# A change to a kernel

A Trainium2 kernel in raw Bass. Each change is traced through the code before it is run; then its result is given, and at the end why.

## The inputs

From the reference program:

~~~python
D_MODEL = 1024
BATCH = 1
SEQ = 256
DEPTH = 1
DEC_BATCH = 1
DEC_SEQ = 64
PAST_LEN = 256
CHUNK = 64
EPS = 1e-6
MLSTM_HEADS = 4
MLSTM_HEAD_DIM = D_MODEL // MLSTM_HEADS
MLSTM_WIDTH = MLSTM_HEADS * MLSTM_HEAD_DIM
CONV_W = 4
GMLP_GROUPS = 4
GMLP_WIDTH = D_MODEL
GMLP_GROUP_DIM = GMLP_WIDTH // GMLP_GROUPS
GMLP_CHUNK = 128
N_MEM = 256
MEM_HEADS = 4
MEM_HEAD_DIM = D_MODEL // MEM_HEADS
MEM_WIDTH = MEM_HEADS * MEM_HEAD_DIM
N_BRANCH = 3
N_GROUPS = 4
EXPERTS_PER_GROUP = 8
N_EXPERTS = N_GROUPS * EXPERTS_PER_GROUP
TOP_K = 2
D_EXPERT = 256
IN_COLS = 4 * MLSTM_WIDTH + 2 * MLSTM_HEADS + 2 * GMLP_WIDTH + MEM_WIDTH + N_BRANCH * D_MODEL
kernel_name = "hybrid_mlstm_gmlp_memattn_hmoe_step"
~~~

The reference program's inputs, by name, type and shape:

~~~text
x_prompt: float32 [1, 256, 1024]
x_sample: float32 [1, 64, 1024]
mem_prompt: float32 [1, 256, 1024]
cache_mem_k: float32 [1, 1, 256, 4, 256]
cache_mem_v: float32 [1, 1, 256, 4, 256]
state_mlstm_C: float32 [1, 1, 4, 256, 256]
state_mlstm_n: float32 [1, 1, 4, 256]
state_mlstm_m: float32 [1, 1, 4]
state_mlstm_conv: float32 [1, 1, 3, 2048]
norm_mix_g: float32 [1, 1024]
w_in: float32 [1, 1024, 10248]
mlstm_i_b: float32 [1, 4]
mlstm_f_b: float32 [1, 4]
mlstm_conv_w: float32 [1, 4, 2048]
mlstm_conv_b: float32 [1, 2048]
mlstm_norm_g: float32 [1, 1024]
gmlp_norm_g: float32 [1, 1024]
gmlp_norm_b: float32 [1, 1024]
gmlp_w_s: float32 [1, 4, 128, 128]
gmlp_b_s: float32 [1, 4, 128]
mem_norm_g: float32 [1, 1024]
w_mem_k: float32 [1, 1024, 1024]
w_mem_v: float32 [1, 1024, 1024]
w_br_mlstm: float32 [1, 1024, 1024]
w_br_gmlp: float32 [1, 1024, 1024]
w_br_mem: float32 [1, 1024, 1024]
w_out: float32 [1, 1024, 1024]
norm_moe_g: float32 [1, 1024]
w_router_group: float32 [1, 1024, 4]
b_router_group: float32 [1, 4]
w_router_expert: float32 [1, 1024, 32]
b_router_expert: float32 [1, 32]
w_exp_gate: float32 [1, 32, 1024, 256]
w_exp_up: float32 [1, 32, 1024, 256]
w_exp_down: float32 [1, 32, 256, 1024]
norm_final_g: float32 [1024]
~~~

## The kernel

This version passes the check below. Parts that the changes do not touch are left out, as marked.

~~~python
import numpy as np
from contextlib import ExitStack
import concourse.bass as bass
from concourse import mybir
FP32 = mybir.dt.float32
FP32R = mybir.dt.float32r
I32 = mybir.dt.int32
U32 = mybir.dt.uint32
ALU = mybir.AluOpType
ACT = mybir.ActivationFunctionType
AX = mybir.AxisListType
D = 1024
KC = D // 128
TP, TS = 256, 64
T = TP + TS
TILES = [(0, 128), (128, 128), (256, 64)]
H, HD = 4, 256
CW = 4
NMEM = 256
G, EPG, DE = 4, 8, 256
E = G * EPG
EPS = 1e-6
QSCALE = HD ** -0.5
RING = 2
UW = 2048
RAWW = (CW - 1) + TP + (CW - 1) + TS
SRAW = CW - 1 + TP
CONVW = RAWW - (CW - 1)
WTW = TP + 128 + TS
SLOTS = 128
LEVELS = -(-T // SLOTS)
NS = 6
STREAM = []
# ... lines 34 to 38 left out
NU = len(STREAM)
AT = {what: u for u, what in enumerate(STREAM)}
NQ = 2 * KC
QK0, V0, O0, I0, F0, U0, GV0, MQ0, GATE0 = 0, 2048, 3072, 4096, 4100, 4104, 5128, 6152, 7176
P_MIX, P_MEM, P_MOE, P_HN, P_CW, P_CB, P_ALL = 0, 8, 16, 24, 32, 96, 112
def make_steps():
    units, steps = [], []
    def step(kind, *args, ring="ms", eng="D", **kw):
        steps.append(dict(kind=kind, args=args, ring=ring, eng=eng, **kw))
    def unit(*what):
        units.append(what)
        return len(units) - 1
# ... lines 51 to 83 left out
        n = unit("w_in", QK0 + u * 256)
        for c in (2 * u, 2 * u + 1):
            step("qk", c, ring="pj", eng="A", unit=n, last=c % 2 == 1)
            f, h = events.pop(0)
            f(h)
    step("attention_done", ring=None, eng=None)
    for u in range(4):
        n = unit("w_in", V0 + u * 256)
        for i in range(3):
            step("v", u, i, ring="pj", eng="A", unit=n, last=i == 2)
        if u == 1:
            step("cvT", 0, eng="A")
            step("cvT", 1, eng="A")
    kt = lambda h: (step("kt", h, 0), step("kt", h, 1))
    ss = lambda h: (step("ss", h),)
    num = lambda h: tuple(step("num", h, i) for i in range(3))
    c1 = lambda h: (step("c1", h, 0, 0, eng="A"), step("c1", h, 0, 1, eng="A"), step("c1", h, 1, 0), step("c1", h, 1, 1))
    events = [(kt, 0), (ss, 0), (ss, 1), (num, 0), (c1, 0), (kt, 1), (ss, 2), (num, 1), (c1, 1), (kt, 2), (ss, 3),
              (num, 2), (c1, 2), (kt, 3), (num, 3), (c1, 3)]
    def event():
        if events:
            f, h = events.pop(0)
            f(h)
    for u in range(4):
        n = unit("w_in", O0 + u * 256)
        for c in (2 * u, 2 * u + 1):
            step("o", c, ring="pj", eng="A", unit=n, last=c % 2 == 1)
            event()
    def branch_out(b, w, ev=lambda: None):
        for u in range(4):
            ng = unit("w_in", GATE0 + b * D + u * 256)
            nb = unit(w, u * 256)
            for c in (2 * u, 2 * u + 1):
                step("gate", b, c, ring="pj", eng="A", unit=ng, last=c % 2 == 1)
            for c in (2 * u, 2 * u + 1):
                step("br", b, c, ring="pj", eng="D", unit=nb, last=c % 2 == 1)
                ev()
    branch_out(2, "w_br_mem", event)
    step("heads_done", ring=None, eng=None)
    events = [(lambda k: step("hT", k // 2, k % 2), k) for k in range(6)]
    for u in range(4):
        n = unit("w_in", GV0 + u * 256)
        for i in range(3):
            step("gv", u, i, ring="pj", eng="A", unit=n, last=i == 2)
            if u >= 1:
                event()
    step("gv_norm", ring=None, eng=None)
    for u in range(4):
        n = unit("w_in", U0 + u * 256)
        for c in (2 * u, 2 * u + 1):
            step("u", c, ring="pj", eng="A", unit=n, last=c % 2 == 1)
    events = [(lambda k: step("sp", k), k) for k in range(8)]
    branch_out(0, "w_br_mlstm", event)
# ... lines 137 to 149 left out
STEPS, UNITS = make_steps()
NBANK = {"pj": 4, "ms": 4}
# ... lines 152 to 162 left out
def build_kernel(nc, ins, outs):
    I, O = ins, outs
    ctx = ExitStack()
    with ctx:
        def sb(name, shape, dt=FP32):
            return ctx.enter_context(nc.sbuf_tensor(name, shape, dt))
        def sem(name):
            return ctx.enter_context(nc.semaphore(name))
        place = [0]
        ARENA = 48544
        ARENA_AT = 229344 - 4 * ARENA
        arena = nc.alloc_sbuf_tensor_at("arena", [128, ARENA], FP32, offset=ARENA_AT, align_bytes=32)
        def rounded(name, off, *dims):
            return nc.alloc_sbuf_tensor_at(name, [128, *dims], FP32R, offset=ARENA_AT + 4 * off, align_bytes=32)
        def at(off, *dims):
            n = int(np.prod(dims))
            assert off + n <= ARENA, (off, n)
            v = arena[:, off:off + n]
            if len(dims) == 2:
                v = v.rearrange("p (a b) -> p a b", b=dims[1])
            elif len(dims) == 3:
                v = v.rearrange("p (a b c) -> p a b c", b=dims[1], c=dims[2])
            elif len(dims) == 4:
                v = v.rearrange("p (a b c d) -> p a b c d", b=dims[1], c=dims[2], d=dims[3])
            return v
        def region(n):
            place[0] += n
            return place[0] - n
        x_tm = at(region(3 * D), 3, D)
        XN0 = region(2 * KC * T)
        xn_r = rounded("xn_r", XN0, 2, KC, T)
        XS = region(3 * D)
        xs_tm = at(XS, 3, D)
        h_tm = at(XS, 3, D)
        R_IG, R_F, R_AB, R_EX, R_LF, R_BC, R_A, R_M, R_MM = range(9)
# ... lines 198 to 206 left out
        Q0 = region(0)
# ... lines 208 to 216 left out
        def take(*dims):
            v = at(off[0], *dims)
            off[0] += int(np.prod(dims))
            return v
# ... lines 221 to 224 left out
        gv_tm = at(Q0, 3, D)
        place[0] += -place[0] % 8
        B0 = place[0]
# ... lines 228 to 242 left out
        mix_r = rounded("mix_r", B0, 2, KC, T)
        v_tm = take(3, H, HD + 2)
        oT = take(KC, T)
        uT = oT
        kw = take(3, HD)
        qpT = take(2, 2, TS)
        C0 = take(2, 2, HD + 2)
        mixT = take(KC, T)
        sg = take(2, T)
        assert off[0] <= ARENA and off[0] - B0 >= 0, off[0]
        gm_g = at(BR0 + 2 * UW, D)
        y_tm = at(Q0, 3, D)
        hnT = at(B0 + 2 * KC * T, KC, T)
        SLOT_AT = (XN0, BR0, Q0, Q0 + 2 * UW, RING0, SP0)
        w_r = [rounded(f"w_r{k}", o, 2, UW) for k, o in enumerate(SLOT_AT)]
        raw_w = [at(o + UW, UW) for o in SLOT_AT]
        hn_r = rounded("hn_r", SP0, 2, 3, KC, 128)
        yo = rounded("yo", SP0 + 2 * UW, 2, D)
        ohT = rounded("ohT", SP0 + 3 * UW, G, 3 * 128)
        hid = at(SP0 + 3 * UW + G * 384, 2, DE)
# ... lines 263 to 291 left out
        before = sb("before", [128, 128])
# ... lines 293 to 327 left out
        pj = ctx.enter_context(nc.psum_tensor("pj", [128, 4, 512], FP32))
        ms = ctx.enter_context(nc.psum_tensor("ms", [128, 4, 512], FP32))
        BANKS = {"pj": pj, "ms": ms}
# ... lines 331 to 339 left out
        ready = {"pj": sem("pj_ready"), "ms": sem("ms_ready")}
        freed = {(r, e): sem(f"{r}_evacuated_{e}") for r in ("pj", "ms") for e in "AD"}
# ... lines 342 to 350 left out
        s_mout = sem("m_out")
        s_c0 = [sem("C0_loaded0"), sem("C0_loaded1")]
        s_c0n, s_vones = sem("n0_placed"), sem("v_ones")
        s_st, s_hsq = sem("sT_ready"), sem("h_squared")
        s_c1out, s_s1out = sem("C1_prompt_out"), sem("C1_sample_out")
        s_c1s = sem("C1_sample_ready")
        s_hn = sem("h_scaled")
        s_mix, s_wsT = sem("gate_used"), sem("wsT_masked")
        s_bs, s_spm = sem("spatial_bias_loaded"), sem("u_gated")
        s_gng, s_gnd, s_gvout = sem("gn_loaded"), sem("gv_normed"), sem("gv_out")
        s_nfg, s_gm = sem("nf_g_loaded"), sem("moe_g_loaded")
        s_lgx, s_lge, s_route, s_pone = sem("router_arg"), sem("router_exp"), sem("routed"), sem("expert_weights_split")
        s_hnh, s_hnl = sem("hn_high"), sem("hn_rest")
        u_hi, u_lo = sem("dense_unit_high"), sem("dense_unit_rest")
        u0_hi, u0_lo = sem("first_unit_half_high"), sem("first_unit_half_rest")
        s_xnh, s_xnl, s_mnh, s_mnl = sem("xn_high"), sem("xn_rest"), sem("mn_high"), sem("mn_rest")
        s_avh, s_hTh, s_hTl = sem("attention_high"), sem("heads_high"), sem("heads_rest")
        s_uh, s_ul, s_mixh, s_mixl = sem("u_high"), sem("u_rest"), sem("mixture_high"), sem("mixture_rest")
        m_full = [sem(f"expert_unit_full{i}") for i in range(NS)]
# ... lines 370 to 380 left out
        NPJ, NMS = len(_ring_steps["pj"]), len(_ring_steps["ms"])
        def done(*name):
            s = _by_name[name]
            return freed[s["ring"], s["eng"]], s["evacuated"]
        def until(engine, semaphore, value):
            if not isinstance(value, int) or value > 0:
                engine.wait_ge(semaphore, value)
        def loaded(lv, u):
            return m_full[u % NS], 32 * (u // NS + 1) + 32 * (NU // NS) * lv
        def bank_of(s):
            return BANKS[s["ring"]][:, s["at"] % 4, :]
        @block.sync
        def _(sp):
# ... lines 394 to 406 left out
            def load_unit(lv, u):
# ... lines 408 to 426 left out
                else:
                    k0 = 0 if part == "A" else 4
                    for j, name in enumerate(("w_exp_gate", "w_exp_up")):
                        src = I[name][0, x].rearrange("(p k) n -> p k n", k=KC)[:, k0:k0 + 4, :]
                        sp.dma_start(dst[:, j * D:(j + 1) * D].rearrange("p (k n) -> p k n", n=DE), src).then_inc(m_full[u % NS], 16)
            for u in range(NU):
                load_unit(0, u)
# ... lines 434 to 439 left out
            for i, (t0, n) in enumerate(TILES):
                sp.wait_ge(s_fin, i + 1)
                dst = O["y_prompt"][0, t0:t0 + n, :] if i < 2 else O["y_sample"][0]
                sp.dma_start(dst, y_tm[0:n, i, :]).then_inc(s_yout, 16)
            sp.wait_ge(s_yout, 48)
        @block.tensor
        def _(pe):
            mm, tr = nc.tensor.matmul, nc.tensor.transpose
            def project(s, out_rows, out_cols, pairs):
                for k, (l, r) in enumerate(pairs):
                    last = mm(bank_of(s)[0:out_rows, 0:out_cols], l, r, start=k == 0, stop=k == len(pairs) - 1)
                return last
            PARTS = ((0, 0), (0, 1), (1, 0))
            def project_parts(s, out_rows, out_cols, pairs):
                return project(s, out_rows, out_cols, [pairs(k, p, q) for k in range(KC) for p, q in PARTS])
            for s in STEPS:
                kind, a = s["kind"], s["args"]
                if s["ring"] is None:
                    continue
                if s["at"] >= 4:
                    prev = _ring_steps[s["ring"]][s["at"] - 4]
                    pe.wait_ge(freed[s["ring"], prev["eng"]], prev["evacuated"])
                b = bank_of(s)
# ... lines 463 to 467 left out
                if kind in ("mq", "qk", "o", "u", "gate", "br"):
                    c = a[-1]
                    src = xn_r
                    if kind == "mq":
                        pe.wait_ge(s_xnl, 3)
                    if kind == "br":
                        src = u_r if a[0] == 1 else br_r
# ... lines 475 to 483 left out
                        pe.wait_ge(s_mnl, a[1] + 1)
                        pe.wait_ge(u0_lo, 1)
                    for k in range(KC):
                        if n == 0 and k == KC // 2:
                            pe.wait_ge(u_lo, 1)
                        for m, (p, q) in enumerate(PARTS):
                            last = mm(b[:, 0:256], mn_r[:, p, k, a[1] * 128:a[1] * 128 + 128], w[:, q, k, :], start=k + m == 0, stop=k == KC - 1 and m == 2)
                elif kind in ("v", "gv"):
                    t0, n = TILES[a[1]]
                    last = project_parts(s, n, 256, lambda k, p, q: (xn_r[:, p, k, t0:t0 + n], w[:, q, k, :]))
                elif kind == "res":
                    t0, n = TILES[a[1]]
                    for k in range(KC):
                        if a == (0, 0):
                            pe.wait_ge(s_mixl, k + 1)
                        for m, (p, q) in enumerate(PARTS):
                            last = mm(b[0:n, 0:256], mix_r[:, p, k, t0:t0 + n], w[:, q, k, :], start=k + m == 0, stop=k == KC - 1 and m == 2)
                elif kind == "xT":
                    i, half = a
                    n = TILES[i][1]
                    pe.wait_ge(s_xs, i + 1)
                    for j in range(4):
                        last = tr(b[:, j * 128:j * 128 + n], xs_tm[0:n, i, (4 * half + j) * 128:(4 * half + j + 1) * 128], ident[0:n, 0:n])
                elif kind == "memT":
                    i, half = a
                    pe.wait_ge(s_mem[i], 16)
# ... lines 510 to 654 left out
            def gather(lv):
                until(pe, m_add, 6 * G * lv)
                until(pe, m_yl, 2 * G * lv)
                pe.wait_ge(m_onehot, 3 * lv + 3)
                pe.wait_ge(s_hnl, 3 * lv + 3)
                for q in range(NQ):
                    c, part = q // 2, q % 2
                    if q >= 4:
                        pe.wait_ge(m_xg, NQ * lv + q - 3)
                    for i in range(3):
                        last = mm(gather_banks[q % 4], hn_r[:, part, i, c, :], og[:, i, :, :].rearrange("p g s -> p (g s)"), start=i == 0, stop=i == 2)
                    last.then_inc(m_gather, 1)
            def slot_weights(lv):
                pe.wait_ge(s_pone, 1)
                until(pe, m_htl, E * lv)
                for g in range(G):
                    for part in range(2):
                        for i in range(3):
                            last = mm(ms[:, 0, g * EPG:(g + 1) * EPG], og[:, i, g, :], pone_r[:, part, i, g * EPG:(g + 1) * EPG],
                                      start=g + part + i == 0, stop=part + i == 3, skip_group_check=True)
                last.then_inc(m_comb, 1)
            def onehots_T(lv, g):
                if g >= 2:
                    pe.wait_ge(m_ohT, G * lv + g - 1)
                for i in range(3):
                    last = tr(ms[:, 2 + g % 2, i * 128:(i + 1) * 128], og_f[:, i, g, :], ident[:, :])
                last.then_inc(m_tr, 1)
# ... lines 682 to 697 left out
            def hidden_T(lv, x):
                pe.wait_ge(m_hid, E * lv + x + 1)
                until(pe, m_htl, E * lv + x - 1)
                if x < 2:
                    pe.wait_ge(m_combined, lv + 1)
                for c in range(2):
                    last = tr(ms[:, x % 2, c * 128:c * 128 + 128], hid[:, x % 2, c * 128:c * 128 + 128], ident[:, :])
                last.then_inc(m_ht, 1)
            def down(lv, x):
                u, e = AT[x, "D"], x % EPG
                pe.wait_ge(m_lo, NU * lv + u + 1)
                pe.wait_ge(m_htl, E * lv + x + 1)
                if e == 0:
                    until(pe, m_yl, 2 * (G * lv + x // EPG))
                for half in range(2):
                    for c in range(2):
                        for m, (xp, wp) in enumerate(PARTS):
                            last = mm(pj[:, 2 + half, :], hidT[:, x % 2, xp, c, :], w_r[u % NS][:, wp, c * D + half * 512:c * D + half * 512 + 512],
                                      start=e == 0 and c + m == 0, stop=e == EPG - 1 and c == 1 and m == 2)
                last.then_inc(m_used, 1)
            def scatter(lv, g, o):
                i, half = o // 2, o % 2
                gg = G * lv + g
                if o == 0:
                    pe.wait_ge(m_yl, 2 * gg + 2)
                    pe.wait_ge(m_ohT, G * (lv + 1))
                    until(pe, m_add, 6 * gg)
                elif o >= 2:
                    pe.wait_ge(m_add, 6 * gg + o - 1)
                for part in range(2):
                    last = mm(ms[:, 2 + half, :], ohT[:, g, i * 128:(i + 1) * 128], yo[:, part, half * 512:half * 512 + 512], start=part == 0, stop=part == 1)
                last.then_inc(m_scatter, 1)
# ... lines 730 to 757 left out
        def _(act):
            af = nc.scalar.activation
            chained = [0]
            def link(ins):
                chained[0] += 1
                ins.then_inc(achain, 1)
                act.wait_ge(achain, chained[0])
# ... lines 765 to 772 left out
            def unit_first_part(n):
                act.wait_ge(unit_full[n % RING], 16 * (n // RING + 1))
                if n >= RING:
                    act.wait_ge(ready["pj"], _last_use[n - RING] + 1)
                af(unit_r[n % RING][:, 0, :], ringw[:, n % RING, :], ACT.Copy).then_inc(u_hi, 1)
            def first_unit_high(half, signal):
                cs = slice(half * (UW // 2), half * (UW // 2) + UW // 2)
                af(unit_r[0][:, 0, cs], ringw[:, 0, cs], ACT.Copy).then_inc(signal, 1)
            def memory_squares(i):
                af(xs_tm[:, i, :], mem_tm[:, i, :], ACT.Square, accum_out=ssx[:, 3 + i:4 + i]).then_inc(s_ss, 1)
            def unit_high(lv, u):
                act.wait_ge(*loaded(lv, u))
                af(w_r[u % NS][:, 0, :], raw_w[u % NS], ACT.Copy).then_inc(m_hi, 1)
            def hn_high(i):
                n = TILES[i][1]
                af(hn_r[0:n, 0, i, :, :], xs_tm[0:n, i, :].rearrange("t (p k) -> t k p", k=KC), ACT.Copy).then_inc(s_hnh, 1)
            def silu(c):
                act.wait_ge(s_conv, c + 1)
                af(qkT[:, c, 0:TP], cvb[:, c % 2, 0:TP], ACT.Silu)
                af(qkT[:, c, TP:T], cvb[:, c % 2, SRAW:SRAW + TS], ACT.Silu).then_inc(s_silu, 1)
            for s in STEPS:
                kind, a = s["kind"], s["args"]
                mine = s["ring"] and s["eng"] == "A"
                if mine:
                    b, free = bank_of(s), freed[s["ring"], "A"]
                    act.wait_ge(ready[s["ring"]], s["at"] + 1)
                if kind == "memnorm":
                    act.wait_ge(s_mem[1], 16)
# ... lines 801 to 804 left out
                elif kind == "xnorm":
                    act.wait_ge(s_x, 48)
                    for i, (t0, n) in enumerate(TILES):
                        af(xs_tm[0:n, i, :], x_tm[0:n, i, :], ACT.Square, accum_out=ssx[0:n, i:i + 1]).then_inc(s_ss, 1)
                    act.wait_ge(s_var, 2)
                    af(sd[:, 0:3], var[:, 0:3], ACT.Sqrt).then_inc(s_sd, 1)
# ... lines 811 to 858 left out
                elif kind == "av":
                    h, which = a
                    t0, n = (0, TP) if which == 0 else (TP, TS)
                    act.wait_ge(ready["ms"], s["at"] + 1)
                    af(br_r[:, 0, 2 * h:2 * h + 2, t0:t0 + n], bank_of(s)[:, 0:2 * n].rearrange("p (a t) -> p a t", t=n), ACT.Copy).then_inc(s_avh, 1)
                elif kind == "qk":
                    c, = a
# ... lines 866 to 877 left out
                    af(o[:, 0:TP], b[:, 0:TP], ACT.Identity, bias=prT[:, P_CB + c:P_CB + c + 1], scale=w)
                    af(o[:, SRAW:SRAW + TS], b[:, TP:T], ACT.Identity, bias=prT[:, P_CB + c:P_CB + c + 1], scale=w).then_inc(free, 1)
                elif kind == "attention_done":
                    silu(14)
                    silu(15)
                    act.wait_ge(s_memout, 64)
                    act.wait_ge(*done("av", 3, 1))
                elif kind == "v":
                    u, i = a
                    n = TILES[i][1]
                    af(v_tm[0:n, i, u, 0:HD], b[0:n, 0:HD], ACT.Copy).then_inc(free, 1)
                elif kind == "cvT":
                    af(cvs[:, a[0], :], b[0:48, 0:128], ACT.Copy).then_inc(free, 1)
                elif kind == "o":
                    af(oT[:, a[0], :], b[:, 0:T], ACT.Sigmoid).then_inc(free, 1)
                elif kind == "num":
                    h, i = a
                    n = TILES[i][1]
                    act.wait_ge(*done("num", h, i))
                    if h + i:
                        act.wait_ge(s_hsq, 3 * h + i)
                    af(junk[0:n, :], h_tm[0:n, i, h * HD:h * HD + HD], ACT.Square, accum_out=ssx[0:n, 5 + 4 * i + h:6 + 4 * i + h]).then_inc(s_hsq, 1)
                elif kind == "c1" and a[1] == 0:
                    h, _, dk = a
                    if h >= 1 and dk == 0:
                        act.wait_ge(s_c1out, 32 * h)
                    af(c1p[:, dk, 0:HD + 1], b[:, 0:HD + 1], ACT.Copy).then_inc(free, 1)
                elif kind == "gate":
                    c = a[1]
# ... lines 907 to 910 left out
                elif kind == "heads_done":
                    act.wait_ge(s_var, 3)
                    af(sd[:, 5:17], var[:, 5:17], ACT.Sqrt).then_inc(s_sd, 1)
                    act.wait_ge(*done("num", 3, 2))
                    act.wait_ge(*done("c1", 3, 1, 1))
                    act.dma_start(gn_g, I["gmlp_norm_g"][0, :].partition_broadcast(128)).then_inc(s_gng, 16)
                    act.dma_start(gn_b, I["gmlp_norm_b"][0, :].partition_broadcast(128)).then_inc(s_gng, 16)
                elif kind == "gv":
                    u, i = a
                    n = TILES[i][1]
                    af(gv_tm[0:n, i, u * 256:u * 256 + 256], b[0:n, 0:256], ACT.Gelu_apprx_tanh).then_inc(free, 1)
                elif kind == "hT" and a[1] == 1:
                    i = a[0]
                    t0, n = TILES[i]
                    act.wait_ge(*done("hT", i, 1))
                    if i == 0:
                        act.wait_ge(*done("br", 2, 7))
                    af(br_r[:, 0, :, t0:t0 + n], oT[:, :, t0:t0 + n], ACT.Copy).then_inc(s_hTh, 1)
                elif kind == "sp":
                    c, = a
                    act.wait_ge(s_spm, c + 1)
                    if c == 0:
                        act.wait_ge(s_c1out, 32 * H)
                        act.wait_ge(s_s1out, 32 * H)
                    af(u_r[:, 0, c, :], uT[:, c, :], ACT.Copy).then_inc(s_uh, 1)
                elif kind == "br" and a[0] == 1:
                    c = a[1]
                    act.wait_ge(s_mix, 16 + c + 1)
                    af(mix_r[:, 0, c, :], mixT[:, c, :], ACT.Copy).then_inc(s_mixh, 1)
                elif kind == "u":
                    if a[0] == 0:
                        act.wait_ge(s_hTl, 3)
                    af(uT[:, a[0], :], b[:, 0:T], ACT.Gelu_apprx_tanh).then_inc(free, 1)
                    if a[0] == 2:
                        act.wait_ge(s_var, 4)
# ... lines 946 to 980 left out
            def x_copy(lv, q):
                act.wait_ge(m_gather, NQ * lv + q + 1)
                af(xg[:, q // 2, q % 2, :], gather_banks[q % 4], ACT.Copy).then_inc(m_xg, 1)
            def silu_gate(lv, x):
                act.wait_ge(m_used, NU * lv + AT[x, "B"] + 1)
                until(act, m_hid, E * lv + x - 1)
                af(sgh[:, x % 2, :], pj[:, x % 2, 0:DE], ACT.Silu).then_inc(m_silu, 1)
            def hidden_high(lv, x):
                act.wait_ge(m_ht, E * lv + x + 1)
                if x >= 2:
                    act.wait_ge(m_used, NU * lv + AT[x - 2, "D"] + 1)
                af(hidT[:, x % 2, 0, :, :].rearrange("p a b -> p (a b)"), ms[:, x % 2, 0:DE], ACT.Copy).then_inc(m_hth, 1)
            def onehots_T(lv, g):
                act.wait_ge(m_tr, G * lv + g + 1)
                af(ohT[:, g, :], ms[:, 2 + g % 2, 0:384], ACT.Copy).then_inc(m_ohT, 1)
            def y_high(lv, g):
                act.wait_ge(m_used, NU * lv + AT[EPG * g + EPG - 1, "D"] + 1)
                until(act, m_scatter, 6 * (G * lv + g))
                for half in range(2):
                    af(yo[:, 0, half * 512:half * 512 + 512], pj[:, 2 + half, :], ACT.Copy).then_inc(m_yh, 1)
# ... lines 1001 to 1038 left out
        def _(dve):
            v = nc.vector
            chained = [0]
            def link(ins):
                chained[0] += 1
                ins.then_inc(dchain, 1)
                dve.wait_ge(dchain, chained[0])
            def refine(k, c0, c1, signal=None):
                dve.wait_ge(s_sd, k)
                link(v.reciprocal(rs[:, c0:c1], sd[:, c0:c1]))
                link(v.tensor_tensor(nt[:, c0:c1], rs[:, c0:c1], rs[:, c0:c1], ALU.mult))
                link(v.tensor_tensor(nt[:, c0:c1], nt[:, c0:c1], var[:, c0:c1], ALU.mult))
                link(v.tensor_scalar(nt[:, c0:c1], nt[:, c0:c1], -0.5, 1.5, ALU.mult, ALU.add))
                last = v.tensor_tensor(rs[:, c0:c1], rs[:, c0:c1], nt[:, c0:c1], ALU.mult)
                if signal is None:
                    link(last)
                else:
                    last.then_inc(signal, 1)
# ... lines 1057 to 1060 left out
            def token_onehots():
                for i in range(3):
                    v.tensor_tensor(og[:, i, :, :], slotno[:, :].unsqueeze(1).to_broadcast([128, G, SLOTS]),
                                    key[:, i, :].unsqueeze(2).to_broadcast([128, G, SLOTS]), ALU.is_equal).then_inc(m_onehot, 1)
            def hn_rest(lv, i):
                n = TILES[i][1]
                dve.wait_ge(s_hnh, 3 * lv + i + 1)
                v.tensor_tensor(hn_r[0:n, 1, i, :, :], xs_tm[0:n, i, :].rearrange("t (p k) -> t k p", k=KC), hn_r[0:n, 0, i, :, :], ALU.subtract).then_inc(s_hnl, 1)
            def unit_second_part(n):
                dve.wait_ge(u_hi, n + 1)
                v.tensor_tensor(unit_r[n % RING][:, 1, :], ringw[:, n % RING, :], unit_r[n % RING][:, 0, :], ALU.subtract).then_inc(u_lo, 1)
            def rest(dst, x, high, count, value, signal):
                dve.wait_ge(count, value)
                v.tensor_tensor(dst, x, high, ALU.subtract).then_inc(signal, 1)
            def unit_rest(lv, u):
                dve.wait_ge(m_hi, NU * lv + u + 1)
                v.tensor_tensor(w_r[u % NS][:, 1, :], raw_w[u % NS], w_r[u % NS][:, 0, :], ALU.subtract).then_inc(m_lo, 1)
            def conv(c):
                dve.wait_ge(*done("qk", c))
                link(v.tensor_copy(raw[:, c % 4, SRAW:SRAW + CW - 1], stT[:, 0:48].rearrange("p (j c) -> p c j", c=16)[:, c, :]))
                r, o = raw[:, c % 4, :], cvb[:, c % 2, :]
                for j in range(CW - 1):
                    ins = v.scalar_tensor_tensor(o, r[:, j:j + CONVW], prT[:, P_CW + 16 * j + c:P_CW + 16 * j + c + 1], o, ALU.mult, ALU.add)
                    if j < CW - 2:
                        link(ins)
                ins.then_inc(s_conv, 1)
            def heads_rest(i):
                t0, n = TILES[i]
                rest(br_r[:, 1, :, t0:t0 + n], oT[:, :, t0:t0 + n], br_r[:, 0, :, t0:t0 + n], s_hTh, i + 1, s_hTl)
            for s in STEPS:
# ... lines 1091 to 1225 left out
                elif kind == "c1" and a[1] == 1:
# ... lines 1227 to 1229 left out
                    if dk == 0:
                        dve.wait_ge(s_c0[h % 2], 16 * (h // 2 + 1))
                        dve.wait_ge(s_c0n, max(h, 1))
                    v.scalar_tensor_tensor(c1s[:, dk, 0:HD + 1], C0[:, h % 2, dk, 0:HD + 1], wbc[:, h, TS:TS + 1], b[:, 0:HD + 1], ALU.mult, ALU.add).then_inc(free, 1)
                    if dk == 1 and h < 2:
                        dve.wait_ge(*done("c1", h, 1, 1))
# ... lines 1236 to 1246 left out
                    t0, n = TILES[i]
                    if i == 0 and half == 0:
                        dve.wait_ge(*done("o", 7))
                    elif half == 0:
                        heads_rest(i - 1)
                    for j in range(4):
                        c = 4 * half + j
                        ins = v.scalar_tensor_tensor(oT[:, c, t0:t0 + n], b[:, j * 128:j * 128 + n], prT[:, P_HN + c:P_HN + c + 1], oT[:, c, t0:t0 + n], ALU.mult, ALU.mult)
                    ins.then_inc(free, 1)
                elif kind == "gv_norm":
                    heads_rest(2)
                    dve.wait_ge(*done("gv", 3, 2))
                    v.memset(gv_tm[64:128, 2, :], 0.0)
                    for i, (t0, n) in enumerate(TILES):
                        for q in range(2):
                            ins = v.bn_stats(bst[0:n, i, 6 * q:6 * q + 6], gv_tm[0:n, i, 512 * q:512 * q + 512])
                        link(ins)
                        link(v.bn_aggr(bag[0:n, i, :], bst[0:n, i, :]))
                        ins = v.tensor_scalar(var[0:n, 17 + i:18 + i], bag[0:n, i, 1:2], EPS, None, ALU.add)
                    ins.then_inc(s_var, 1)
                elif kind == "u" and a[0] in (3, 5, 7):
# ... lines 1268 to 1270 left out
                    for i, (t0, n) in list(enumerate(TILES))[a[0] // 2 - 1:a[0] // 2]:
                        link(v.tensor_scalar(gv_tm[0:n, i, :], gv_tm[0:n, i, :], bag[0:n, i, 0:1], rs[0:n, 17 + i:18 + i], ALU.subtract, ALU.mult))
                        link(v.tensor_tensor(gv_tm[0:n, i, :], gv_tm[0:n, i, :], gn_g[0:n, :], ALU.mult))
                        v.tensor_tensor(gv_tm[0:n, i, :], gv_tm[0:n, i, :], gn_b[0:n, :], ALU.add).then_inc(s_gnd, 1)
                elif kind == "sp":
                    c, = a
# ... lines 1277 to 1283 left out
                    v.tensor_tensor(spb[:, 0:TP].rearrange("p (i t) -> p i t", t=128), b[:, 0:TP].rearrange("p (i t) -> p i t", t=128),
                                    bsb[:, g:g + 1, :].to_broadcast([128, 2, 128]), ALU.add)
                    v.tensor_tensor(spb[:, TP:T], b[:, TP:T], bsb[:, g, 0:TS], ALU.add).then_inc(free, 1)
                    dve.wait_ge(*done("sp", c))
                    v.tensor_tensor(uT[:, c, :], uT[:, c, :], spb[:, :], ALU.mult).then_inc(s_spm, 1)
# ... lines 1289 to 1299 left out
                        v.tensor_tensor(sg[:, k % 2, :], b[:, 0:T], sg[:, k % 2, :], ALU.mult).then_inc(free, 1)
                        dve.wait_ge(*done("br", br, c))
                        v.tensor_tensor(mixT[:, c, :], mixT[:, c, :], sg[:, k % 2, :], ALU.add).then_inc(s_mix, 1)
                        if br == 1:
                            for j in range(max(c - 1, 0), c if c < 7 else 8):
                                rest(mix_r[:, 1, j, :], mixT[:, j, :], mix_r[:, 0, j, :], s_mixh, j + 1, s_mixl)
                elif kind == "res":
                    u, i = a
                    n = TILES[i][1]
                    v.tensor_tensor(x_tm[0:n, i, u * 256:u * 256 + 256], x_tm[0:n, i, u * 256:u * 256 + 256], b[0:n, 0:256], ALU.add).then_inc(free, 1)
                    if (u, i) == (1, 0):
                        unit_rest(0, 0)
                        unit_rest(0, 1)
                    if u == 3:
                        dve.wait_ge(s_ss, 6 + i)
                        c = 20 + i
                        v.tensor_scalar(var[:, c:c + 1], ssx[:, c:c + 1], 1.0 / D, EPS, ALU.mult, ALU.add).then_inc(s_var, 1)
                        refine(5 + i, c, c + 1)
                        if i == 0:
                            dve.wait_ge(s_gm, 16)
                        v.scalar_tensor_tensor(xs_tm[0:n, i, :], x_tm[0:n, i, :], rs[0:n, c:c + 1], gm_g[0:n, :], ALU.mult, ALU.mult).then_inc(s_xs, 1)
                elif kind == "hnT" and a[1] == 0:
                    i = a[0]
                    t0, n = TILES[i]
                    v.tensor_copy(hnT[:, 0:4, t0:t0 + n], b.rearrange("p (a t) -> p a t", t=128)[:, :, 0:n]).then_inc(free, 1)
                elif kind == "router":
# ... lines 1326 to 1330 left out
                    dve.wait_ge(s_par3, 16 * 4)
                    dve.wait_ge(ready["ms"], s["at"] + 1)
                    v.tensor_scalar(lgT[0:G + E, :], bank_of(s)[0:G + E, 0:T], wrb[:, 0:1], None, ALU.add).then_inc(freed["ms", "D"], 1)
                elif kind == "lgt":
                    v.tensor_copy(lg[:, 0:2, :].rearrange("p a b -> p (a b)"), b[:, 0:2 * (G + E)])
# ... lines 1336 to 1388 left out
            def hidden(lv, x):
                dve.wait_ge(m_silu, E * lv + x + 1)
                until(dve, m_ht, E * lv + x - 1)
                v.scalar_tensor_tensor(hid[:, x % 2, :], pj[:, x % 2, DE:2 * DE], comb[:, x:x + 1], sgh[:, x % 2, :], ALU.mult, ALU.mult).then_inc(m_hid, 1)
            def hidden_rest(lv, x):
                dve.wait_ge(m_hth, E * lv + x + 1)
                v.tensor_tensor(hidT[:, x % 2, 1, :, :].rearrange("p a b -> p (a b)"), ms[:, x % 2, 0:DE], hidT[:, x % 2, 0, :, :].rearrange("p a b -> p (a b)"),
                                ALU.subtract).then_inc(m_htl, 1)
            def y_rest(lv, g):
                for half in range(2):
                    dve.wait_ge(m_yh, 2 * (G * lv + g) + half + 1)
                    cols_ = slice(half * 512, half * 512 + 512)
                    v.tensor_tensor(yo[:, 1, cols_], pj[:, 2 + half, :], yo[:, 0, cols_], ALU.subtract).then_inc(m_yl, 1)
            def add_result(lv, g, o):
                i, half = o // 2, o % 2
                n = TILES[i][1]
                dve.wait_ge(m_scatter, 6 * (G * lv + g) + o + 1)
                x_ = x_tm[0:n, i, half * 512:half * 512 + 512]
                v.tensor_tensor(x_, x_, ms[0:n, 2 + half, :], ALU.add).then_inc(m_add, 1)
# ... lines 1408 to 1451 left out
            for i, (t0, n) in enumerate(TILES):
                v.scalar_tensor_tensor(y_tm[0:n, i, :], x_tm[0:n, i, :], rs[0:n, i:i + 1], nf_g[0:n, :], ALU.mult, ALU.mult).then_inc(s_fin, 1)
        @block.gpsimd
        def _(pool):
            g = nc.gpsimd
            pchain = ctx.enter_context(nc.semaphore("pool_chain"))
            chained = [0]
            def link(ins):
                chained[0] += 1
                ins.then_inc(pchain, 1)
                pool.wait_ge(pchain, chained[0])
# ... lines 1463 to 1465 left out
            g.iota(iota[:, :], pattern=[[1, E]], base=0, channel_multiplier=0, allow_small_or_imprecise_dtypes=True)
            g.iota(slotno[:, :], pattern=[[1, SLOTS]], base=1, channel_multiplier=0, allow_small_or_imprecise_dtypes=True)
            link(g.iota(iog[:, :, :], pattern=[[0, 3], [1, G]], base=0, channel_multiplier=0, allow_small_or_imprecise_dtypes=True))
            link(g.memset(iog[64:128, 2, :], -5.0))
            link(g.memset(before[:, :], 1.0))
            g.affine_select(out=before[:, :], in_=before[:, :], compare_op=ALU.is_gt, fill=0.0, base=0, pattern=[[1, 128]], channel_multiplier=-1)
            link(g.memset(sel[0:H, :, :], 0.0))
            g.affine_select(out=sel[0:H, :, :], in_=sel[0:H, :, :], compare_op=ALU.not_equal, fill=1.0, base=0, pattern=[[-1, H], [0, 128]], channel_multiplier=1).then_inc(s_const, 1)
            pool.wait_ge(s_const, 2)
            def load_cache_k(h):
                pool.dma_start(cmk[:, h % 2, :, :], I["cache_mem_k"][0, 0, :, h, :].rearrange("(j p) d -> p j d", p=128)).then_inc(s_cachek[h % 2], 16)
            def load_cache_v(h):
                pool.dma_start(cmv[:, h % 2, :, :], I["cache_mem_v"][0, 0, :, h, :].rearrange("(j p) d -> p j d", p=128)).then_inc(s_cachev[h % 2], 16)
            def load_state(h):
                pool.dma_start(C0[:, h % 2, :, 0:HD], I["state_mlstm_C"][0, 0, h].rearrange("(k p) e -> p k e", p=128)).then_inc(s_c0[h % 2], 16)
            g.memset(wif, 0.0).then_inc(s_wifz, 1)
            pool.wait_ge(s_wifz, 1)
            for c0, col in ((0, I0), (32, F0)):
                pool.dma_start(wif[:, :, c0:c0 + H], I["w_in"][0, :, col:col + H].rearrange("(k p) n -> p k n", p=128)).then_inc(s_par, 16)
# ... lines 1485 to 1497 left out
            for s in STEPS:
# ... lines 1499 to 1509 left out
                elif kind == "cols":
                    pool.wait_ge(s_g3, 1)
                    pool.dma_start(O["mlstm_m_prompt"][0, 0, :].rearrange("(h a) -> h a", a=1), rows[0:H, R_MM, TP - 1:TP]).then_inc(s_mout, 16)
                    pool.dma_start(O["mlstm_m_sample"][0, 0, :].rearrange("(h a) -> h a", a=1), rows[0:H, R_MM, T - 1:T]).then_inc(s_mout, 16)
                elif kind == "paramsync":
                    pool.wait_ge(*done("memv", 3, 1))
                    for name, src in (("mem_k_prompt", memk), ("mem_v_prompt", memv)):
                        for i in range(2):
                            pool.dma_start(O[name][0, 0, i * 128:(i + 1) * 128].rearrange("p h d -> p (h d)"), src[:, i, :]).then_inc(s_memout, 16)
                elif kind == "attention_done":
                    pool.wait_ge(s_memout, 64)
                    pool.wait_ge(*done("av", 3, 1))
                    load_state(0)
                    load_state(1)
                elif kind == "av" and a[1] == 1 and a[0] < 2:
                    pool.wait_ge(*done("av", a[0], 1))
                    load_cache_v(a[0] + 2)
                elif kind == "ka" and a[1] == 1 and a[0] < 2:
                    pool.wait_ge(*done("ka", a[0], 1))
                    load_cache_k(a[0] + 2)
                elif kind == "qk":
                    c, = a
                    pool.wait_ge(*done("qk", c))
                    for seq, t0 in ((0, TP), (1, RAWW - CW + 1)):
# ... lines 1534 to 1546 left out
                elif kind == "u" and a[0] == 7:
                    pool.wait_ge(s_gnd, 3)
                    pool.dma_start(O["gmlp_v_sample"][0, 0], gv_tm[0:64, 2, :]).then_inc(s_gvout, 16)
            pool.wait_ge(s_nfg, 16)
            pool.wait_ge(s_mout, 32)
# ... lines 1552 to 1556 left out
INS = ["x_prompt", "x_sample", "mem_prompt", "cache_mem_k", "cache_mem_v", "state_mlstm_C", "state_mlstm_n", "state_mlstm_m", "state_mlstm_conv",
# ... lines 1558 to 1560 left out
OUTS = [("y_prompt", (1, TP, D)), ("y_sample", (1, TS, D)), ("mem_k_prompt", (1, 1, NMEM, H, HD)), ("mem_v_prompt", (1, 1, NMEM, H, HD)),
# ... lines 1562 to 1564 left out
def kernel(**inputs):
# ... lines 1566 to 1569 left out
    for name in INS:
        a = np.ascontiguousarray(inputs[name])
        arrays["in_" + name] = a
        ins[name] = nc.dram_tensor("in_" + name, a.shape, mybir.dt.from_np(a.dtype), kind="ExternalInput").ap()
    for name, shape in OUTS:
        outs[name] = nc.dram_tensor("out_" + name, shape, FP32, kind="ExternalOutput").ap()
# ... lines 1576 to 1579 left out
~~~

## The check

Each version is built for the chip and then run in the instruction-level simulator with its race detector on. The run must end, and the outputs must be finite and agree with the reference within bounds. A version can fail by a data race, a semaphore race, a deadlock, NaN or inf, wrong values, a read of memory that it has not written, or a refusal by the build. The simulator fills memory that was never written with NaN and refuses most reads of bytes that still belong to an earlier tile.

## Change 1, to the kernel above

~~~diff
--- before.py
+++ after.py
@@ -90,7 +90,7 @@
     for u in range(4):
         n = unit("w_in", V0 + u * 256)
         for i in range(3):
-            step("v", u, i, ring="pj", eng="A", unit=n, last=i == 2)
+            step("v", u, i, ring="pj", eng="AAD"[i], unit=n, last=i == 2)
         if u == 1:
             step("cvT", 0, eng="A")
             step("cvT", 1, eng="A")
@@ -124,7 +124,7 @@
     for u in range(4):
         n = unit("w_in", GV0 + u * 256)
         for i in range(3):
-            step("gv", u, i, ring="pj", eng="A", unit=n, last=i == 2)
+            step("gv", u, i, ring="pj", eng="AAD"[i], unit=n, last=i == 2)
             if u >= 1:
                 event()
     step("gv_norm", ring=None, eng=None)
@@ -250,6 +250,10 @@
         mixT = take(KC, T)
         sg = take(2, T)
         assert off[0] <= ARENA and off[0] - B0 >= 0, off[0]
+        MIX0 = B0 + 3 * H * (HD + 2) + KC * T + 3 * HD + 2 * 2 * TS + 2 * 2 * (HD + 2)
+        pair_v = rounded("pair_v", MIX0, KC, 2, TS)
+        pair_gv = rounded("pair_gv", Q0 + 3 * D, KC, 2, TS)
+        pair_mix = rounded("pair_mix", MIX0, KC, 2, TS)
         gm_g = at(BR0 + 2 * UW, D)
         y_tm = at(Q0, 3, D)
         hnT = at(B0 + 2 * KC * T, KC, T)
@@ -357,6 +361,7 @@
         s_hn = sem("h_scaled")
         s_mix, s_wsT = sem("gate_used"), sem("wsT_masked")
         s_bs, s_spm = sem("spatial_bias_loaded"), sem("u_gated")
+        s_gelu, s_pair, s_top = sem("gv_sample_gelu"), sem("sample_parts_paired"), sem("sample_high_copied")
         s_gng, s_gnd, s_gvout = sem("gn_loaded"), sem("gv_normed"), sem("gv_out")
         s_nfg, s_gm = sem("nf_g_loaded"), sem("moe_g_loaded")
         s_lgx, s_lge, s_route, s_pone = sem("router_arg"), sem("router_exp"), sem("routed"), sem("expert_weights_split")
@@ -450,6 +455,11 @@
                     last = mm(bank_of(s)[0:out_rows, 0:out_cols], l, r, start=k == 0, stop=k == len(pairs) - 1)
                 return last
             PARTS = ((0, 0), (0, 1), (1, 0))
+            def project_samples(s, x_s, w):
+                for k in range(KC):
+                    for q in range(2):
+                        last = mm(bank_of(s)[:, 0:256], x_s[:, k, :, :], w[:, q, k, :], start=k + q == 0, stop=k == KC - 1 and q == 1)
+                return last
             def project_parts(s, out_rows, out_cols, pairs):
                 return project(s, out_rows, out_cols, [pairs(k, p, q) for k in range(KC) for p, q in PARTS])
             for s in STEPS:
@@ -490,14 +500,22 @@
                             last = mm(b[:, 0:256], mn_r[:, p, k, a[1] * 128:a[1] * 128 + 128], w[:, q, k, :], start=k + m == 0, stop=k == KC - 1 and m == 2)
                 elif kind in ("v", "gv"):
                     t0, n = TILES[a[1]]
-                    last = project_parts(s, n, 256, lambda k, p, q: (xn_r[:, p, k, t0:t0 + n], w[:, q, k, :]))
+                    if a[1] == 2:
+                        pe.wait_ge(s_pair, 2 if kind == "v" else 4)
+                        last = project_samples(s, pair_v if kind == "v" else pair_gv, w)
+                    else:
+                        last = project_parts(s, n, 256, lambda k, p, q: (xn_r[:, p, k, t0:t0 + n], w[:, q, k, :]))
                 elif kind == "res":
                     t0, n = TILES[a[1]]
-                    for k in range(KC):
-                        if a == (0, 0):
-                            pe.wait_ge(s_mixl, k + 1)
-                        for m, (p, q) in enumerate(PARTS):
-                            last = mm(b[0:n, 0:256], mix_r[:, p, k, t0:t0 + n], w[:, q, k, :], start=k + m == 0, stop=k == KC - 1 and m == 2)
+                    if a[1] == 2:
+                        pe.wait_ge(s_pair, 6)
+                        last = project_samples(s, pair_mix, w)
+                    else:
+                        for k in range(KC):
+                            if a == (0, 0):
+                                pe.wait_ge(s_mixl, k + 1)
+                            for m, (p, q) in enumerate(PARTS):
+                                last = mm(b[0:n, 0:256], mix_r[:, p, k, t0:t0 + n], w[:, q, k, :], start=k + m == 0, stop=k == KC - 1 and m == 2)
                 elif kind == "xT":
                     i, half = a
                     n = TILES[i][1]
@@ -786,6 +804,10 @@
             def hn_high(i):
                 n = TILES[i][1]
                 af(hn_r[0:n, 0, i, :, :], xs_tm[0:n, i, :].rearrange("t (p k) -> t k p", k=KC), ACT.Copy).then_inc(s_hnh, 1)
+            def sample_gelu(u):
+                act.wait_ge(*done("gv", u, 2))
+                g_ = gv_tm[0:TS, 2, u * 256:u * 256 + 256]
+                af(g_, g_, ACT.Gelu_apprx_tanh).then_inc(s_gelu, 1)
             def silu(c):
                 act.wait_ge(s_conv, c + 1)
                 af(qkT[:, c, 0:TP], cvb[:, c % 2, 0:TP], ACT.Silu)
@@ -885,7 +907,9 @@
                 elif kind == "v":
                     u, i = a
                     n = TILES[i][1]
-                    af(v_tm[0:n, i, u, 0:HD], b[0:n, 0:HD], ACT.Copy).then_inc(free, 1)
+                    if i == 2:
+                        act.wait_ge(ready["pj"], s["at"] + 1)
+                    af(v_tm[0:n, i, u, 0:HD], bank_of(s)[0:n, 0:HD], ACT.Copy).then_inc(s_top if i == 2 else free, 1)
                 elif kind == "cvT":
                     af(cvs[:, a[0], :], b[0:48, 0:128], ACT.Copy).then_inc(free, 1)
                 elif kind == "o":
@@ -918,7 +942,15 @@
                 elif kind == "gv":
                     u, i = a
                     n = TILES[i][1]
-                    af(gv_tm[0:n, i, u * 256:u * 256 + 256], b[0:n, 0:256], ACT.Gelu_apprx_tanh).then_inc(free, 1)
+                    if i == 2:
+                        act.wait_ge(ready["pj"], s["at"] + 1)
+                        af(gv_tm[0:n, i, u * 256:u * 256 + 256], bank_of(s)[0:n, 0:256], ACT.Copy).then_inc(s_top, 1)
+                    else:
+                        af(gv_tm[0:n, i, u * 256:u * 256 + 256], b[0:n, 0:256], ACT.Gelu_apprx_tanh).then_inc(free, 1)
+                        if i == 1 and u:
+                            sample_gelu(u - 1)
+                elif kind == "gv_norm":
+                    sample_gelu(3)
                 elif kind == "hT" and a[1] == 1:
                     i = a[0]
                     t0, n = TILES[i]
@@ -1253,9 +1285,15 @@
                         c = 4 * half + j
                         ins = v.scalar_tensor_tensor(oT[:, c, t0:t0 + n], b[:, j * 128:j * 128 + n], prT[:, P_HN + c:P_HN + c + 1], oT[:, c, t0:t0 + n], ALU.mult, ALU.mult)
                     ins.then_inc(free, 1)
+                elif kind in ("v", "gv") and a[1] == 2:
+                    u = a[0]
+                    x_ = v_tm[0:TS, 2, u, 0:HD] if kind == "v" else gv_tm[0:TS, 2, u * 256:u * 256 + 256]
+                    dve.wait_ge(s_top, u + 1 if kind == "v" else u + 5)
+                    v.tensor_tensor(x_, x_, b[TS:2 * TS, 0:256], ALU.add).then_inc(free, 1)
                 elif kind == "gv_norm":
                     heads_rest(2)
-                    dve.wait_ge(*done("gv", 3, 2))
+                    dve.wait_ge(*done("gv", 3, 1))
+                    dve.wait_ge(s_gelu, 4)
                     v.memset(gv_tm[64:128, 2, :], 0.0)
                     for i, (t0, n) in enumerate(TILES):
                         for q in range(2):
@@ -1306,7 +1344,10 @@
                 elif kind == "res":
                     u, i = a
                     n = TILES[i][1]
-                    v.tensor_tensor(x_tm[0:n, i, u * 256:u * 256 + 256], x_tm[0:n, i, u * 256:u * 256 + 256], b[0:n, 0:256], ALU.add).then_inc(free, 1)
+                    x_ = x_tm[0:n, i, u * 256:u * 256 + 256]
+                    if i == 2:
+                        link(v.tensor_tensor(x_, x_, b[TS:2 * TS, 0:256], ALU.add))
+                    v.tensor_tensor(x_, x_, b[0:n, 0:256], ALU.add).then_inc(free, 1)
                     if (u, i) == (1, 0):
                         unit_rest(0, 0)
                         unit_rest(0, 1)
@@ -1472,6 +1513,9 @@
             link(g.memset(sel[0:H, :, :], 0.0))
             g.affine_select(out=sel[0:H, :, :], in_=sel[0:H, :, :], compare_op=ALU.not_equal, fill=1.0, base=0, pattern=[[-1, H], [0, 128]], channel_multiplier=1).then_inc(s_const, 1)
             pool.wait_ge(s_const, 2)
+            def pair_samples(dst, x_r):
+                for part in range(2):
+                    g.tensor_copy(dst[:, :, part, :], x_r[:, part, :, TP:T]).then_inc(s_pair, 1)
             def load_cache_k(h):
                 pool.dma_start(cmk[:, h % 2, :, :], I["cache_mem_k"][0, 0, :, h, :].rearrange("(j p) d -> p j d", p=128)).then_inc(s_cachek[h % 2], 16)
             def load_cache_v(h):
@@ -1519,6 +1563,14 @@
                 elif kind == "attention_done":
                     pool.wait_ge(s_memout, 64)
                     pool.wait_ge(*done("av", 3, 1))
+                    pool.wait_ge(s_xnl, 3)
+                    pair_samples(pair_v, xn_r)
+                elif kind == "heads_done":
+                    pool.wait_ge(*done("num", 3, 2))
+                    pair_samples(pair_gv, xn_r)
+                elif kind == "res" and a == (0, 0):
+                    pool.wait_ge(s_mixl, 8)
+                    pair_samples(pair_mix, mix_r)
                     load_state(0)
                     load_state(1)
                 elif kind == "av" and a[1] == 1 and a[0] < 2:
~~~

### Trace

1. The diff in order.
   - `make_steps`: `v` and `gv` of tile 2 move from engine A to D.
   - Arena: `pair_v` and `pair_mix` at MIX0, `pair_gv` at Q0 + 3*D, each [128, 8, 2, 64] FP32R.
   - Semaphores `s_gelu`, `s_pair`, `s_top` are added.
   - PE: `project_samples`, with `s_pair` waits of 2, 4 and 6 for `v`, `gv` and `res` of tile 2.
   - ACT: `sample_gelu`; `v` and `gv` of tile 2 copy the upper half and increment `s_top`; a `gv_norm` branch.
   - DVE: adds of `b[TS:2*TS]`, waits on `s_top`, `gv_norm` waits for `s_gelu` 4, and `res` of tile 2 gets two adds.
   - Pool: `pair_samples`, with branches at `attention_done`, `heads_done` and `res` (0,0). The lines `load_state(0)` and `load_state(1)` end up below the new branches.

2. Geometry of the pair operands. The takes before `mixT` are 3*4*258 = 3096, 8*320 = 2560, 3*256 = 768, 2*2*64 = 256 and 2*2*258 = 1032, in all 7712 words. MIX0 uses the same sum. 7712 is a multiple of 8 and B0 is rounded to 8, so the 32-byte alignment holds. A pair tensor takes 8*2*64 = 1024 words, and `mixT` takes 2560, so the pair fits in it. The start value of `off[0]` is left out; the terms match B0 in form. `pair_gv` begins just past `gv_tm`, which ends at Q0 + 3072.

3. Arithmetic of `project_samples`. The stationary operand `x_s[:, k, :, :]` gives 128 columns: high part samples 0..63, rest 64..127. With q = 0 and 1, rows 0..63 hold high*high + high*rest, and rows 64..127 hold rest*high + rest*rest. Adding both halves gives the old three products plus the small rest*rest term. The start flag is set at k+q = 0 and stop at k = 7, q = 1. The output is 256 fp32 columns, half a bank. Values are sound.

4. Is the `s_pair` count consistent? Each `pair_samples` has two copies of one increment each: 2 after `attention_done`, 4 after `heads_done`, 6 at `res`. These are all Pool instructions. One per-instruction question remains, whether a count of 2 could be met by a later call; the second call comes after `done("num", 3, 2)`, which follows the first `v` use in the PE order, so the values separate.

5. Evacuation of `v` tile 2, u = 0. ACT waits `ready["pj"]`, copies rows 0..63 into `v_tm` and raises `s_top` to 1. DVE waits `s_top >= 1`, adds rows 64..127 from the bank and increments freed D. PE reuses the bank after freed D, which follows ACT's read through `s_top`. For u = 3 the wait is 4; for `gv` u = 0..3 it is 5..8, matching four `v` increments before. The add has one PSUM and one SBUF input, so VectorE is within the Trainium skill's PSUM page, which allows at most one PSUM tensor input. ACT and DVE do not touch the bank together.

6. Gelu of `gv`. `sample_gelu(u-1)` is issued after `gv` (u, 1), for u = 1..3, and `sample_gelu(3)` at `gv_norm`: four increments. DVE waits `s_gelu` 4. Each gelu waits `done("gv", u, 2)`, which DVE raises after its add. For u = 0, DVE's add needs only `s_top` 5, issued by ACT earlier. No cycle here.

7. Now the Pool hunk, which inserts lines between the two waits of `attention_done` and the loads that stood beneath them. Before:
   `pool.wait_ge(*done("av", 3, 1))`, `load_state(0)`, `load_state(1)`.
   After, the `attention_done` branch is the two waits, `pool.wait_ge(s_xnl, 3)` and `pair_samples(pair_v, xn_r)`. Then come the `elif kind == "heads_done"` and `elif kind == "res" and a == (0, 0)` branches, and the last of these holds
   `pool.wait_ge(s_mixl, 8)`, `pair_samples(pair_mix, mix_r)`, `load_state(0)`, `load_state(1)`.
   The loads now belong to the `res` (0,0) step.

8. Who consumes them? `load_state(h)` increments `s_c0[h % 2]` by 16. On DVE, for the step ("c1", 0, 1, 0), h = 0 and dk = 0:
   `dve.wait_ge(s_c0[h % 2], 16 * (h // 2 + 1))`, so `s_c0[0] >= 16`.
   For h = 1 it is `s_c0[1] >= 16`, for h = 2 `s_c0[0] >= 32`.
   The `c1` events are in the list popped during the `o` steps: (kt,0), (ss,0), (ss,1), (num,0), (c1,0) ... Eight `o` steps pop eight events, so c1 for head 0 comes with the fifth, after `o` 4. All of this is long before `heads_done`, branches 0 and 1 and `res`.

9. Can Pool reach `res` (0,0) while DVE stands there? It needs `pool.wait_ge(s_mixl, 8)`. `s_mixl` is raised by DVE's `rest(mix_r[:, 1, j, :], ...)` in the `br == 1` branch, after the c1 step in the same DVE stream. DVE waits in order, so it never arrives. Pool would even stop sooner: at `heads_done` it waits `done("num", 3, 2)`, and `num` of head 3 follows c1 of head 0 in the ms ring. The ms ring has four banks, and PE waits on `freed` of the step four places back; the D-evacuated c1 bank is never freed, so PE stops within a few steps.

10. Could another call supply head 0? The Pool loop's lines after the `qk` branch are left out. Heads 2 and 3 need a second load per buffer, and a load into the buffer that head 0 uses would have to follow head 0's c1. Nothing in the diff adds a call, and head 0's load was in the moved lines. So `s_c0[0]` stays at 0 at the c1 wait. Any `num` work on `C0` (lines left out) would meet the same lack no later.

11. Remaining places. `pair_v` is written after av (3,1) and `s_memout` 64, the same gates under which the adjacent `C0` was loaded. `pair_mix` overwrites `mixT` after `s_mixl` 8; each `rest` reads `mixT` and follows ACT's read by `s_mixh`, so both readers are done. `res` of tile 2 links its first add before the second, which orders the same-engine read-after-write that the Trainium skill's VectorE page says DRAIN does not protect. ACT's in-place gelu reads what DVE's add wrote, behind `done("gv", u, 2)`. Names left out, such as PE waits on `v`, would follow `done`; the D increment for tile 2 follows ACT's earlier copies through `s_top`.

12. Weighing. The numerics, counts and operands of the pairing close. The displaced loads do not: DVE waits for `s_c0[0]` to reach 16, Pool issues that DMA only after `s_mixl` reaches 8, and DVE produces `s_mixl` only after that wait. The cycle holds on every schedule, and no earlier certain fault was found. The forecast is a hang in the heads phase.

Verdict before the run: it deadlocks (chance of passing: 2 in 100).

### Result

The version deadlocked.

~~~text
DeadlockException: Deadlock detected!
simulate(): machine quiescent with 9 timeline(s) still parked — deadlock:
  Core 0: DVE waits for PE, PE waits for PL, PL waits for ACT, ACT waits for DVE.
  The program has branches, so an instruction said to be still to come may never run.
  Core 0: DVE is stuck at I-11389 (TensorScalarPtr, kernel.py:1254): ms_ready (Sem119) is 60 and must be >= 61. PE I-2795 (Matmult, kernel.py:625) would add 1, but comes 3 instructions after I-2792, where PE is stuck; 56 more instructions would add to it.
  Core 0: PE is stuck at I-2792 (EventSemaphore, just before kernel.py:623): C0_loaded0 (Sem149) is 0 and must be >= 16. PL I-13492 (DMACopy, kernel.py:1524) would add 16, but comes 4 instructions after I-13487, where PL is stuck; 1 more instruction would add to it.
  Core 0: PL is stuck at I-13487 (DMACopy, kernel.py:1595): ms_evacuated_A (Sem122) is 10 and must be >= 12. ACT I-9350 (Activation, kernel.py:928) would add 1, but comes 3 instructions after I-9345, where ACT is stuck; 10 more instructions would add to it.
  Core 0: ACT is stuck at I-9345 (EventSemaphore, just before kernel.py:923): ms_evacuated_D (Sem123) is 50 and must be >= 51. DVE I-11395 (TensorScalarPtr, kernel.py:1257) would add 1, but comes 3 instructions after I-11389, where DVE is stuck; 45 more instructions would add to
~~~

## Trying a fix

Steps 7 to 10 found it: `C0_loaded0` is 0 where PE needs 16 because `load_state(0)` sits under `res` (0,0). The cycle closes at `num` of head 0, before c1: ACT awaits `ms_evacuated_D` 51. Both loads belong at `attention_done`.

~~~diff
--- before.py
+++ after.py
@@ -1564,4 +1564,6 @@
                     pool.wait_ge(s_memout, 64)
                     pool.wait_ge(*done("av", 3, 1))
+                    load_state(0)
+                    load_state(1)
                     pool.wait_ge(s_xnl, 3)
                     pair_samples(pair_v, xn_r)
@@ -1572,6 +1574,4 @@
                     pool.wait_ge(s_mixl, 8)
                     pair_samples(pair_mix, mix_r)
-                    load_state(0)
-                    load_state(1)
                 elif kind == "av" and a[1] == 1 and a[0] < 2:
                     pool.wait_ge(*done("av", a[0], 1))
~~~

Both loads regain their old gates at `attention_done`, so `C0_loaded0` reaches 16 before head 0 needs it, and no count or space changes. The failed run already went past the `v` steps and `pair_v`. Still unrun are `pair_gv` over whatever lay at Q0 + 3*D, the `s_gelu` hand-over and `pair_mix` over `mixT`. Their printed waits close, but left-out readers or writers there are the remaining risk, so a pass is likely. Chance of passing: 86 in 100.

The patched version passed the check.

The pass bears out that the deadlock goes once both loads stand at `attention_done` again, and shows that the paired `gv` and `res` steps, which the deadlocked run never reached, hold in the simulator; the patched version was not run on a chip. The patch cures the fault. It adds no wait and gives up no part of the pairing. The forecast's risk from left-out readers or writers was a guess, and the check found no such fault. Its two hunks ran together, so neither is proven alone.

## Why change 1 failed

The deciding rule comes from the code and the message: each engine takes its stream in order, and a wait is never met when every instruction that could meet it needs, directly or through other engines, work that the waiter does only after the wait. Here PE waits for C0_loaded0, and both Pool DMAs that would still raise it come after a Pool wait for ACT. ACT waits for DVE, and DVE waits for a matmul that stands behind PE's wait.

Before the change the two loads stood directly under the waits of `attention_done`, which need nothing from the `num` or c1 steps, so they were issued before any consumer of `C0` ran.

A chip would be harmed too: the semaphore waits form a cycle in the program, and the run would hang (not run).

The trace in hindsight. The verdict was right, and steps 7 and 8 decided it by following the displaced loads to their consumers.
- Step 9: "the D-evacuated c1 bank is never freed, so PE stops within a few steps" is false. PE stops at its own wait for C0_loaded0 >= 16.
- Step 9: "Pool would even stop sooner: at `heads_done`" is false. Pool stops earlier still, at I-13487, on ms_evacuated_A 10 of 12.
- Step 12: "DVE waits for `s_c0[0]` to reach 16" names a wait that is in the code, but DVE did not reach it. DVE is stuck on ms_ready, 60 of 61, and `s_mixl` is not in the reported cycle.

Step 10 rested on left-out lines for later loads and for PE's use of `C0`. Its remark that `num` would meet the lack no later fits PE's stop. The patched version passes with the pairing unchanged, which supports steps 2 to 6 and 11 in the simulator.

To carry over. When a change inserts `elif` branches inside an engine's step dispatch, check which branch the statements below the insertion now belong to. For each displaced DMA, compare its new place in the queue with the first wait on its semaphore on any engine.
